# A change to a kernel

A Trainium2 kernel in Tile for eight cores. Each change is traced through the code before it is run; then its result is given, and at the end why.

## The inputs

From the reference program:

~~~python
D_MODEL = 1024
BATCH = 1
SEQ = 512
DEPTH = 2
GRID_W = 64
CTX_LEN = 256
HEAD_DIM = 64
N_HEADS = D_MODEL // HEAD_DIM
A_HEADS = 3 * N_HEADS // 8
A_KV = 2
B_HEADS = N_HEADS // 4
C_HEADS = N_HEADS - A_HEADS - B_HEADS
C_KV = 2
MIX_WIDTH = N_HEADS * HEAD_DIM
WINDOW = 128
A_BLOCK = 128
NA_KH = 8
NA_KW = 16
NA_QCOLS = 16
NA_SLAB = NA_QCOLS + NA_KW
C_BLOCK = 128
FFN_HIDDEN = ((8 * D_MODEL + 3 * 256 - 1) // (3 * 256)) * 256
ROPE_THETA = 10000.0
EPS = 1e-6
NEG_INF = -1e30
_IN_WIDTHS = (A_HEADS * HEAD_DIM, A_KV * HEAD_DIM, A_KV * HEAD_DIM,
              B_HEADS * HEAD_DIM, B_HEADS * HEAD_DIM, B_HEADS * HEAD_DIM,
              C_HEADS * HEAD_DIM, C_KV * HEAD_DIM, C_KV * HEAD_DIM)
IN_WIDTH = sum(_IN_WIDTHS)
IN_SPLIT_POINTS = tuple(int(v) for v in np.cumsum(_IN_WIDTHS)[:-1])
kernel_name = 'hymba_style_diffusion_hybrid_block'
_drawn_inputs = setup_float32
def setup_float32(seed: int = 0) -> dict:
    key = jax.random.key(0)
    ks = jax.random.split(key, 17)
    f32 = jnp.float32
    def nrm(k, shape, s):
        return jax.random.normal(k, shape, f32) * s
    return {
        'x': nrm(ks[0], (BATCH, SEQ, D_MODEL), 1.0),
        'c': nrm(ks[1], (BATCH, D_MODEL), 1.0),
        'ctx': nrm(ks[2], (BATCH, CTX_LEN, D_MODEL), 1.0),
        'c_ctx': nrm(ks[3], (D_MODEL,), 1.0),
        'w_mod': nrm(ks[4], (DEPTH, D_MODEL, 6 * D_MODEL), 0.5 * D_MODEL ** -0.5),
        'b_mod': nrm(ks[5], (DEPTH, 6 * D_MODEL), 0.01),
        'norm_attn': 1.0 + nrm(ks[6], (DEPTH, D_MODEL), 0.01),
        'norm_ffn': 1.0 + nrm(ks[7], (DEPTH, D_MODEL), 0.01),
        'w_in': nrm(ks[8], (DEPTH, D_MODEL, IN_WIDTH), D_MODEL ** -0.5),
        'qk_norm': 1.0 + nrm(ks[9], (DEPTH, 6, HEAD_DIM), 0.01),
        'sink': nrm(ks[10], (DEPTH, A_HEADS), 0.5),
        'rpb': nrm(ks[11], (DEPTH, B_HEADS, 2 * NA_KH - 1, 2 * NA_KW - 1), 0.1),
        'w_out': nrm(ks[12], (DEPTH, MIX_WIDTH, D_MODEL), MIX_WIDTH ** -0.5),
        'w_gate': nrm(ks[13], (DEPTH, D_MODEL, FFN_HIDDEN), D_MODEL ** -0.5),
        'w_up': nrm(ks[14], (DEPTH, D_MODEL, FFN_HIDDEN), D_MODEL ** -0.5),
        'w_down': nrm(ks[15], (DEPTH, FFN_HIDDEN, D_MODEL), FFN_HIDDEN ** -0.5),
    }
def setup_float32(seed=0):
    import zlib
    import numpy as np
    out = dict(_drawn_inputs(seed))
    spreads = {}
    factors = {'b_mod': 4.519, 'norm_attn': 8.0, 'norm_ffn': 8.0, 'qk_norm': 8.0, 'sink': 8.0, 'rpb': 8.0}
    for name, (base, spread) in spreads.items():
        noise = np.random.default_rng([zlib.crc32(name.encode()), seed]).standard_normal(out[name].shape)
        drawn = base * np.exp(spread * noise) if base else spread * noise
        out[name] = __import__('jax').numpy.asarray(drawn.astype(out[name].dtype))
    for name, factor in factors.items():
        out[name] = (out[name] * factor).astype(out[name].dtype)
    return out
def setup_inputs():
    return {k: jnp.asarray(v).astype(jnp.bfloat16) for k, v in setup_float32(0).items()}
~~~

## The kernel

This version passes the check below.

~~~python
import numpy as np
import ml_dtypes
import concourse.bass as bass
from concourse import mybir
AF = mybir.ActivationFunctionType
OP = mybir.AluOpType
AX = mybir.AxisListType.X
bf = mybir.dt.bfloat16
f16 = mybir.dt.float16
f32 = mybir.dt.float32
f32r = mybir.dt.float32r
ALL = ("core_a", "core_b", "hbm")
GROUPS = [list(range(8))]
NEG = -1e30
EPS = 1e-6
HT = (128, 128, 96)
def input_shard_spec():
    return {
        "w_gate": (None, None, ALL),
        "w_up": (None, None, ALL),
        "w_down": (None, ALL, None),
    }
def _tables():
    p = np.arange(128)
    d = p % 64
    q = (p // 64) * 64 + 63 - d
    cb = np.zeros((128, 384), np.float32)
    cb[:, 0:128] = np.eye(128)
    cb[:, 128:256] = 1.0
    cb[p, 256 + q] = 1.0
    cf = np.zeros((128, 256), np.float32)
    for m in range(128):
        if m % 64 < 32:
            cf[m + 32, m] = -1.0
        else:
            cf[m - 32, m] = 1.0
    cf[:, 128:256] = (p[:, None] // 64) == (p[None, :] // 64)
    t = np.arange(512)
    inv = 10000.0 ** (-np.arange(16, dtype=np.float32) / 16)
    ang = np.concatenate([(t // 64)[:, None] * inv, (t % 64)[:, None] * inv], -1).astype(np.float32)
    cs = np.zeros((3, 128, 1024), np.float32)
    cs[0, :, :512] = np.cos(ang)[:, d % 32].T
    cs[0, :, 512:] = np.sin(ang)[:, d % 32].T
    cs[1, :, :512] = 1.0
    cs[2] = cs[0]
    c = np.arange(896)
    bb = np.zeros((3, 128, 896), np.float32)
    bb[0] = np.where(np.abs(c[None] - 384 - q[:, None]) <= 128, 0, NEG)
    ws = np.clip(q % 64 - 8, 0, 48)[:, None]
    kc = (c % 64)[None]
    bb[1] = np.where((kc >= ws) & (kc < ws + 16), 0, NEG)
    pc = np.zeros((8, 128, 16), np.float32)
    for r in range(8):
        ty = 0 if r < 3 else (1 if r < 5 else 2)
        for l in range(2):
            pc[r, l * 6 + 2 * ty, l * 2] = 0.125
            pc[r, l * 6 + 2 * ty + 1, l * 2 + 1] = 1.0
            for h in range(2):
                if ty == 0:
                    pc[r, l * 6 + 2 * r + h, 4 + l * 2 + h] = 1.0
                else:
                    pc[r, :, 8 + l * 2 + h] = NEG
        pc[r, :, 12] = 1.0 if ty == 1 else 0.0
    b16 = ml_dtypes.bfloat16
    return cb.astype(b16), np.eye(128).astype(np.float16), cf, cs, bb.astype(b16), pc
def kernel(tc, ins, outs):
    nc = tc.nc
    V, A, T, G = nc.vector, nc.scalar, nc.tensor, nc.gpsimd
    cb_n, i16_n, cf_n, cs_n, bb_n, pc_n = _tables()
    cb_d = nc.inline_tensor(cb_n, "tcb")
    i16_d = nc.inline_tensor(i16_n, "ti16")
    cf_d = nc.inline_tensor(cf_n, "tcf")
    cs_d = nc.inline_tensor(cs_n, "tcs")
    bb_d = nc.inline_tensor(bb_n, "tbb")
    pc_d = nc.inline_tensor(pc_n, "tpc")
    pid = nc.sync.partition_id()
    memo = {}
    def table(vals):
        v = vals[0]
        for i in range(1, 8):
            if vals[i] != vals[i - 1]:
                if i not in memo:
                    memo[i] = pid >= i
                v = memo[i] * (vals[i] - vals[i - 1]) + v
        return v
    Q0 = [0, 128, 256, 640, 768, 1408, 1536, 1664]
    K0 = [384, 384, 448, 896, 1024, 1792, 1792, 1856]
    K1 = [384, 448, 448, 960, 1088, 1792, 1856, 1856]
    V0 = [512, 512, 576, 1152, 1280, 1920, 1920, 1984]
    V1 = [512, 576, 576, 1216, 1344, 1920, 1984, 1984]
    TYPE = [0, 0, 0, 1, 1, 2, 2, 2]
    from contextlib import ExitStack
    with ExitStack() as st:
        st.enter_context(nc.allow_non_contiguous_dma(reason="small tables"))
        P = st.enter_context(tc.sbuf_pool(name="pers", bufs=1))
        W = st.enter_context(tc.sbuf_pool(name="work", bufs=1))
        W2 = st.enter_context(tc.sbuf_pool(name="work2", bufs=2))
        W3 = st.enter_context(tc.sbuf_pool(name="work3", bufs=3))
        W4 = st.enter_context(tc.sbuf_pool(name="work4", bufs=4))
        DR = st.enter_context(tc.tile_pool(name="dram", bufs=1, space=bass.MemoryType.DRAM))
        PS = st.enter_context(tc.psum_pool(name="ps1", bufs=8))
        sync = nc.sync.dma_start
        def bank(dt=f32, n=512):
            return PS.tile([128, n], dt, name="bank", tag="bank")
        def pt(shape, dt, name, tag=None):
            return P.tile(shape, dt, name=name, tag=tag or name)
        st.enter_context(tc.manual_schedule(engines={
            mybir.EngineType.PE, mybir.EngineType.DVE, mybir.EngineType.Activation, mybir.EngineType.SP}))
        A.preload_act_table_set("natural_log_exp_and_others")
        def krows(ap):
            return ap.rearrange("(k p) c -> p k c", p=128)
        crow = pt([16, 128], bf, "crow")
        sync(out=crow[0:8, :], in_=ins["c"][0, :].rearrange("(k p) -> k p", p=128))
        nc.scalar.dma_start(out=crow[8:16, :], in_=ins["c_ctx"][:].rearrange("(k p) -> k p", p=128))
        brow = pt([96, 128], bf, "brow")
        nc.scalar.dma_start(out=brow[:], in_=ins["b_mod"][:, :].rearrange("l (j p) -> (l j) p", p=128))
        grow = pt([32, 128], bf, "grow")
        nc.scalar.dma_start(out=grow[0:16, :], in_=ins["norm_attn"][:, :].rearrange("l (j p) -> (l j) p", p=128))
        nc.scalar.dma_start(out=grow[16:32, :], in_=ins["norm_ffn"][:, :].rearrange("l (j p) -> (l j) p", p=128))
        cb = pt([128, 384], bf, "cb")
        sync(out=cb[:], in_=cb_d[:, :])
        i16 = pt([128, 128], f16, "i16")
        sync(out=i16[:], in_=i16_d[:, :])
        xa = [pt([128, 2, 1024], bf, f"xa{s}", f"x{s}") for s in range(3)]
        wm0 = pt([128, 8, 256], bf, "wm0", "wm0")
        def xsrc(s):
            src = ins["ctx"][0] if s == 2 else ins["x"][0, 256 * s:256 * s + 256]
            return src.rearrange("(t p) d -> p t d", p=128)
        sync(out=xa[2][:], in_=xsrc(2))
        sync(out=wm0[:], in_=krows(ins["w_mod"][0])[:, :, bass.ds(pid * 256, 256)])
        sync(out=xa[0][:], in_=xsrc(0))
        def load_win(l):
            w = pt([128, 8, 384], bf, f"win{l}")
            src = krows(ins["w_in"][l])
            for h in range(2):
                queue(w[:, 4 * h:4 * h + 4, 0:128], src[:, 4 * h:4 * h + 4, bass.ds(table(Q0), 128)])
            for i, tb in enumerate((K0, K1, V0, V1)):
                queue(w[:, :, 128 + 64 * i:192 + 64 * i], src[:, :, bass.ds(table(tb), 64)])
            return w
        pending = []
        def queue(dst, src):
            pending.append((dst, src))
        def feed(gate, n=1):
            for i in range(min(n, len(pending))):
                dst, src = pending.pop(0)
                if i == 0:
                    e = dst
                    while len(e.shape) > 2:
                        e = e[:, 0]
                    V.tensor_copy(e[0:1, 0:1], gate)
                sync(out=dst, in_=src)
        win = [load_win(0)]
        for dst, src in pending[0:2]:
            sync(out=dst, in_=src)
        del pending[0:2]
        pc = pt([128, 16], f32, "pc")
        sync(out=pc[:], in_=pc_d[bass.ds(pid, 1)].rearrange("o p f -> (o p) f"))
        qkrow = pt([12, 64], bf, "qkrow")
        sync(out=qkrow[:], in_=ins["qk_norm"][:, :, :].rearrange("l j d -> (l j) d"))
        sinkc = pt([12, 1], bf, "sinkc")
        sync(out=sinkc[:], in_=ins["sink"][:, :].rearrange("l h -> (l h)").unsqueeze(1))
        rrow = pt([60, 31], bf, "rrow")
        for l in range(2):
            sync(out=rrow[30 * l:30 * l + 30, :],
                 in_=ins["rpb"][l, bass.ds(table([0, 0, 0, 0, 2, 2, 2, 2]), 2)].rearrange("h r j -> (h r) j"))
        queue(xa[1][:], xsrc(1))
        cf = pt([128, 256], f32, "cf")
        queue(cf[:], cf_d[:, :])
        zd = DR.tile([60, 128], bf, name="zd")
        braw = []
        def load_bias(l):
            w = pt([128, 29, 64], bf, f"braw{l}", ("braw", "wm0")[l])
            for up in range(2):
                base = zd[:]
                src = bass.AP(base.tensor, base.offset + (30 * l + 1 - up) * 128,
                              [[1, 64], [128, 29], [1, 64]])
                queue(w[64 * up:64 * up + 64], src)
            braw.append(w)
        cs = pt([128, 1024], f32, "cs")
        queue(cs[:], cs_d[bass.ds(table(TYPE), 1)].rearrange("o p f -> (o p) f"))
        load_bias(0)
        bb = pt([128, 896], bf, "bb")
        queue(bb[:], bb_d[bass.ds(table(TYPE), 1)].rearrange("o p f -> (o p) f"))
        wm1 = pt([128, 8, 512], bf, "wm1", "wm")
        for h in range(2):
            queue(wm1[:, 4 * h:4 * h + 4], krows(ins["w_mod"][0])[:, 4 * h:4 * h + 4, bass.ds(pid * 512 + 2048, 512)])
        xrow = [pt([32, 1024], bf, f"xrow{s}", ("x3", "xr1", "xr2")[s]) for s in range(3)]
        for s, src in ((2, ins["ctx"][0, bass.ds(pid * 32, 32)]), (0, ins["x"][0, bass.ds(pid * 32, 32)]),
                       (1, ins["x"][0, bass.ds(pid * 32 + 256, 32)])):
            queue(xrow[s][:], src)
        def load_out(l):
            w = pt([128, 8, 1024], bf, f"wout{l}", "wout")
            for h in range(8):
                queue(w[:, h, :], ins["w_out"][l, 128 * h:128 * h + 128])
            return w
        def load_ffn(l):
            g = pt([128, 8, 352], bf, f"wg{l}")
            u = pt([128, 8, 352], bf, f"wu{l}")
            for w, n in ((g, "w_gate"), (u, "w_up")):
                for h in range(2):
                    queue(w[:, 4 * h:4 * h + 4], krows(ins[n][l])[:, 4 * h:4 * h + 4])
            d = pt([128, 3, 1024], bf, f"wd{l}")
            for h in range(2):
                queue(d[:, h, :], ins["w_down"][l, 128 * h:128 * h + 128])
            queue(d[0:96, 2, :], ins["w_down"][l, 256:352])
            return g, u, d
        wout = [load_out(0)]
        wffn = [load_ffn(0)]
        I = cb[:, 0:128]
        ONES = cb[:, 128:256]
        J = cb[:, 256:384]
        epsc = pt([128, 1], f32, "epsc")
        V.memset(epsc[:], EPS)
        sg = pt([16, 128], f32, "sg")
        cc_ = pt([16, 128], f32, "cclamp")
        V.tensor_scalar(cc_[:], crow[:], -40.0, None, OP.max)
        A.activation(sg[:], cc_[:], AF.Exp, scale=-1.0)
        A.activation(sg[:], sg[:], AF.Ln, bias=1.0)
        A.activation(sg[:], sg[:], AF.Exp, scale=-1.0)
        sc = pt([16, 128], f32, "sc")
        V.tensor_tensor(sc[:], cc_[:], sg[:], OP.mult)
        sch = pt([16, 128], bf, "sch")
        V.tensor_copy(sch[:], sc[:])
        scl = pt([16, 128], bf, "scl")
        V.tensor_tensor(scl[:], sc[:], sch[:], OP.subtract)
        b = bank()
        T.matmul(b[:, 0:16], lhsT=sch[:], rhs=I[0:16, 0:16], start=True, stop=True)
        T.matmul(b[:, 16:32], lhsT=scl[:], rhs=I[0:16, 0:16], start=True, stop=True)
        sc4 = pt([128, 8, 4], bf, "sc4")
        V.tensor_copy(sc4[:].rearrange("p k (c s) -> p c s k", c=2),
                      b[:, 0:32].rearrange("p (c s k) -> p c s k", c=2, s=2))
        def gather(dst, src, ns, stream):
            with tc.collective(replica_groups=GROUPS, shared_outs=[dst], sems=1, stream=stream) as cc:
                inc = cc.remote_dma_broadcast_einops(dst, src, remote_sem=cc.sems[0], repeat="R p f -> S p R f")
                cc.wait_inc(cc.sems[0], inc, acquire=[dst], expected_ns=ns)
        def a2a(dst, src, pat, ns, stream):
            with tc.collective(replica_groups=GROUPS, shared_outs=[dst], sems=1, stream=stream) as cc:
                inc = cc.remote_dma_broadcast_einops(dst, src, remote_sem=cc.sems[0], rearrange=pat)
                cc.wait_inc(cc.sems[0], inc, acquire=[dst], expected_ns=ns)
        vecs = pt([128, 128], f32, "vecs")
        def modulation(w, nj, tag, l, v0, nfeed=0):
            b = bank()
            for j in range(nj):
                for k in range(8):
                    T.matmul(b[:, 4 * j:4 * j + 4], lhsT=w[:, k, j * 128:(j + 1) * 128], rhs=sc4[:, k, :],
                             start=(k == 0), stop=(k == 7))
            m4 = pt([128, nj, 4], f32, f"m4{tag}")
            V.tensor_copy(m4[:], b[:, 0:4 * nj].rearrange("p (j s) -> p j s", j=nj))
            mine = pt([128, nj, 2], f32, f"mmine{tag}")
            V.tensor_tensor(mine[:], m4[:, :, 0:2], m4[:, :, 2:4], OP.add)
            feed(mine[0:1, 0, 0:1], nfeed)
            allm = pt([128, 8, 2 * nj], f32, f"mall{tag}")
            gather(allm[:], mine[:].rearrange("p j s -> p (j s)"), 1000, "m")
            yield
            mv = pt([128, 2, nj, 8], f32, f"mv{tag}")
            bv = vecs[:, 48 * l + 8 * v0:48 * l + 8 * v0 + 8 * nj].unsqueeze(1).broadcast_to([128, 2, 8 * nj])
            V.tensor_tensor(mv[:].rearrange("p s v d -> p s (v d)"),
                            allm[:].rearrange("p r (j s) -> p s (r j)", s=2), bv, OP.add)
            for v, off in ((1, 96), (4, 112)):
                if v0 <= v < v0 + nj:
                    gv = vecs[:, off + 8 * l:off + 8 * l + 8].unsqueeze(1).broadcast_to([128, 2, 8])
                    V.scalar_tensor_tensor(mv[:, :, v - v0, :], mv[:, :, v - v0, :], 1.0, gv, OP.add, OP.mult)
            for v in range(nj):
                M[l, v0 + v] = mv[:, :, v, :]
            yield
        M = {}
        def mvec(l, s, v):
            return M[l, v][:, s // 2, :]
        def bc(ap, n=32):
            return ap.unsqueeze(2).broadcast_to([128, 8, n])
        def warm(n):
            b = bank()
            for _ in range(n):
                T.matmul(b[:, 0:384], lhsT=ONES, rhs=cb[:, 0:384], start=True, stop=True)
        mod_a = modulation(wm0, 2, "a", 0, 0, 5)
        ss = pt([128, 6], f32, "ss")
        rf = pt([128, 6], f32, "rf")
        xh = [pt([128, 2, 1024], f16, f"xh{s}", ("wg1", "wu1", "wd1")[s]) for s in range(3)]
        h0 = [None] * 3
        def square(s):
            for t in range(2):
                jk = W.tile([128, 1024], bf, name=f"junk{t}", tag=("yo", "junk")[t])
                i = 2 * s + t
                if t:
                    A.activation(jk[:], xa[s][:, t, :], AF.Square, accum_out=ss[:, i:i + 1])
                else:
                    V.tensor_tensor_reduce(jk[:], xa[s][:, t, :], xa[s][:, t, :], 1.0, 0.0, OP.mult, OP.add,
                                           accum_out=ss[:, i:i + 1])
        def rstd(s):
            c2 = slice(2 * s, 2 * s + 2)
            A.activation(rf[:, c2], ss[:, c2], AF.Ln, scale=1.0 / 1024, bias=epsc[:, 0:1])
            A.activation(rf[:, c2], rf[:, c2], AF.Exp, scale=-0.5)
        def scale(s):
            for t in range(2):
                i = 2 * s + t
                V.tensor_scalar(xh[s][:, t, :], xa[s][:, t, :], rf[:, i:i + 1], None, OP.mult)
        hb = {}
        def flip(s):
            hb[s] = []
            for d4 in range(2):
                b = bank(f16, 1024)
                for dd in range(4):
                    for t in range(2):
                        o = 256 * dd + 128 * t
                        T.transpose(b[:, o:o + 128], xh[s][:, t, 512 * d4 + 128 * dd:512 * d4 + 128 * dd + 128], i16[:])
                hb[s].append(b)
        def first_h(s):
            h0[s] = W4.tile([128, 8, 256], f16, name=f"h0{s}", tag="hg")
            for d4 in range(2):
                b = hb[s][d4]
                for dd in range(4):
                    k = 4 * d4 + dd
                    gn, sh = mvec(0, s, 1)[:, k:k + 1], mvec(0, s, 0)[:, k:k + 1]
                    if d4:
                        A.activation(h0[s][:, k, :], b[:, 256 * dd:256 * dd + 256], AF.Identity, scale=gn, bias=sh)
                    else:
                        V.tensor_scalar(h0[s][:, k, :], b[:, 256 * dd:256 * dd + 256], gn, sh, OP.mult, OP.add)
        square(2)
        rstd(2)
        scale(2)
        next(mod_a)
        b = bank()
        T.matmul(b[:, 0:96], lhsT=brow[:], rhs=I[0:96, 0:96], start=True, stop=True)
        T.matmul(b[:, 96:128], lhsT=grow[:], rhs=I[0:32, 0:32], start=True, stop=True)
        flip(2)
        square(0)
        V.tensor_copy(vecs[:], b[:, 0:128])
        warm(3)
        rstd(0)
        scale(0)
        selb = pt([12, 8], bf, "selb")
        G.tensor_copy(selb[:], pc[0:12, 0:8])
        qk2 = pt([12, 2, 64], bf, "qk2")
        G.tensor_copy(qk2[:], qkrow[:].unsqueeze(1).broadcast_to([12, 2, 64]))
        sk2 = pt([12, 128], bf, "sk2")
        G.tensor_copy(sk2[:], sinkc[:].broadcast_to([12, 128]))
        gq = pt([128, 4], f32, "gq")
        sink = pt([128, 4], f32, "sinkt")
        nsink = pt([128, 4], f32, "nsink")
        def small_vectors():
            b = bank()
            T.matmul(b[:, 0:4], lhsT=qk2[:].rearrange("p a b -> p (a b)"), rhs=selb[:, 0:4], start=True, stop=True)
            T.matmul(b[:, 4:8], lhsT=sk2[:], rhs=selb[:, 4:8], start=True, stop=True)
            V.tensor_copy(gq[:], b[:, 0:4])
            V.tensor_tensor(sink[:], b[:, 4:8], pc[:, 8:12], OP.add)
            V.tensor_scalar(nsink[:], sink[:], -1.0, None, OP.mult)
        Qz = [[pt([128, 256], f32r, f"Qz{s}{j}") for j in range(2)] for s in range(3)]
        for s in range(3):
            G.memset(Qz[s][0][64:128, :].bitcast(f32), 0.0)
            G.memset(Qz[s][1][0:64, :].bitcast(f32), 0.0)
        Kh = [pt([128, 768], f32r, f"Kh{j}") for j in range(2)]
        KROW = (64, 0)
        for j in range(2):
            G.memset(Kh[j][64 - 64 * j:128 - 64 * j, :].bitcast(f32), 0.0)
            G.memset(Kh[j][KROW[j]:KROW[j] + 1, :].bitcast(f32), 1.0)
        Vt = pt([128, 6, 2, 65], f16, "Vt")
        G.memset(Vt[:, :, :, 64:65], 1.0)
        zt = pt([60, 128], bf, "zt")
        G.memset(zt[:], 0.0)
        G.tensor_scalar(zt[:, 48:79], rrow[:], pc[0:60, 12:13], None, OP.mult)
        sync(out=zd[:], in_=zt[:])
        bias = []
        def make_bias(l):
            bt = pt([128, 2, 896], bf, f"bias{l}")
            for h in range(2):
                (V if l else G).tensor_tensor(bt[:, h, :], braw[l][:, 15 * h:15 * h + 14, :].rearrange("p r c -> p (r c)"), bb[:], OP.add)
            bias.append(bt)
        Rm = pt([128, 128], f32r, "Rm")
        BLK = pt([128, 128], f32r, "BLK")
        xT = [pt([128, 8, 32], f32, f"xT{s}") for s in range(3)]
        def load_residual():
            for s in (2, 0, 1):
                b = bank(bf, 1024)
                for k in range(8):
                    T.transpose(b[:, 32 * k:32 * k + 32], xrow[s][:, 128 * k:128 * k + 128], I[0:32, 0:32])
                A.copy(xT[s][:].rearrange("p a b -> p (a b)"), b[:, 0:256])
        H = [None] * 3
        def norm_gather(l, s, vg):
            gain, shift = mvec(l, s, vg + 1), mvec(l, s, vg)
            sq = W2.tile([128, 8, 32], bf, name="sq")
            A.activation(sq[:], xT[s][:], AF.Square)
            gx = W2.tile([128, 8, 32], f32, name="gx")
            V.tensor_tensor(gx[:], xT[s][:], bc(gain), OP.mult)
            yield
            b = bank()
            for k in range(8):
                T.matmul(b[:, 0:32], lhsT=ONES, rhs=sq[:, k, :], start=(k == 0), stop=(k == 7))
            rs = W2.tile([128, 32], f32, name="rs")
            A.activation(rs[:], b[:, 0:32], AF.Ln, scale=1.0 / 1024, bias=epsc[:, 0:1])
            A.activation(rs[:], rs[:], AF.Exp, scale=-0.5)
            yield
            V.tensor_tensor(gx[:], gx[:], rs[:].unsqueeze(1).broadcast_to([128, 8, 32]), OP.mult)
            h = W2.tile([128, 8, 32], f16, name="h")
            V.tensor_tensor(h[:], gx[:], bc(shift), OP.add)
            hg = W4.tile([128, 8, 8, 32], f16, name="hg", tag="hg")
            gather(hg[:].rearrange("p r k t -> p r (k t)"), h[:].rearrange("p k t -> p (k t)"), 3000, f"s{s}")
            H[s] = hg
        def rhs_of(hg, k):
            return hg[:, k, :] if len(hg.shape) == 3 else hg[:, :, k, :]
        def proj(l, o, hg, c0):
            for k in range(8):
                T.matmul(o, lhsT=win[l][:, k, c0:c0 + 128], rhs=rhs_of(hg, k), start=(k == 0), stop=(k == 7))
        def qkv(l, s, hg, only_kv=False):
            a0 = 256 if only_kv else 0
            sl = slice(a0, 512)
            b = bank()
            if not only_kv:
                proj(l, b[:, 0:256], hg, 0)
            proj(l, b[:, 256:512], hg, 128)
            sq = W2.tile([128, 512], f32r, name="qsq")
            tg = W2.tile([128, 512], f32r, name="tg")
            def square_heads():
                A.activation(sq[:, sl], b[:, sl], AF.Square)
            def gain_heads():
                for w in range(1 if only_kv else 0, 2):
                    o, i, g = tg[:, 256 * w:256 * w + 256], b[:, 256 * w:256 * w + 256], gq[:, 2 * l + w:2 * l + w + 1]
                    if l == 0 and s != 1:
                        V.tensor_scalar(o, i, g, None, OP.mult)
                    else:
                        A.activation(o, i, AF.Identity, scale=g)
            if l == 0 and s == 2:
                gain_heads()
                square_heads()
            else:
                square_heads()
                gain_heads()
            yield
            bv = bank()
            proj(l, bv[:, 0:256], hg, 256)
            vf = W2.tile([128, 256], f16, name="vf")
            A.copy(vf[:], bv[:, 0:256])
            yield
            b2 = bank()
            T.matmul(b2[:, sl], lhsT=BLK[:], rhs=sq[:, sl], start=True, stop=True)
            rs = W2.tile([128, 512], f32, name="qrs")
            A.activation(rs[:, sl], b2[:, sl], AF.Ln, scale=1.0 / 64, bias=epsc[:, 0:1])
            A.activation(rs[:, sl], rs[:, sl], AF.Exp, scale=-0.5)
            y = tg[:].bitcast(f32)
            if s < 2:
                b3 = bank()
                T.matmul(b3[:, sl], lhsT=Rm[:], rhs=tg[:, sl], start=True, stop=True)
                nw = 1 if only_kv else 2
                def r3(ap):
                    return ap.rearrange("p (w t) -> p w t", w=nw)
                def tb(c):
                    return cs[:, c + 256 * s:c + 256 * s + 256].unsqueeze(1).broadcast_to([128, nw, 256])
                t1 = W2.tile([128, 512], f32, name="rt1")
                V.tensor_tensor(r3(t1[:, sl]), r3(y[:, sl]), tb(0), OP.mult)
                t2 = W.tile([128, 512], f32, name="rt2")
                V.tensor_tensor(r3(t2[:, sl]), r3(b3[:, sl]), tb(512), OP.mult)
                V.tensor_tensor(t1[:, sl], t1[:, sl], t2[:, sl], OP.add)
                y = t1[:]
            yield
            bt = bank(f16, 1024)
            for t in range(2):
                T.transpose(bt[:, 128 * t:128 * t + 128], vf[:, 128 * t:128 * t + 128], i16[:])
            V.tensor_copy(Vt[:, 2 * s:2 * s + 2, :, 0:64], bt[:, 0:256].rearrange("p (t h d) -> p t h d", t=2, h=2))
            for j in range(2):
                p = slice(64 * j, 64 * j + 64)
                V.tensor_tensor(Kh[j][p, 256 * s:256 * s + 256], y[p, 256:512], rs[p, 256:512], OP.mult)
            if only_kv:
                return
            yield
            for j in range(2):
                p = slice(64 * j, 64 * j + 64)
                V.tensor_tensor(Qz[s][j][p, :], y[p, 0:256], rs[p, 0:256], OP.mult)
        FEEDS = ({(1, 0): 4, (1, 1): 3}, {(0, 0): 1, (0, 1): 2, (1, 0): 2, (1, 1): 2})
        KEYS = ((0, 1, 2, 3, 4, 5), (0, 1, 2, 3, 4, 5), (4, 5))
        def clear_rows():
            for s in range(2):
                for j in range(2):
                    V.memset(Qz[s][j][KROW[j]:KROW[j] + 1, :].bitcast(f32), 0.0)
        PTs, pss, oAs = {}, {}, [None] * 3
        def head(l, s, j):
            keys = KEYS[s]
            nk = len(keys)
            sk = 2 * l + j
            nm = W4.tile([128, 2, 2], f32, name="nm")
            ng = W4.tile([128, 2], bf, name="ng")
            qs = [Qz[s][j][:, 128 * t:128 * t + 128] for t in range(2)]
            def scores(o, t, ks):
                T.matmul(o, lhsT=qs[t], rhs=Kh[j][:, 256 * ks:256 * ks + 256], start=True, stop=(ks == 2))
                if ks < 2:
                    c = 384 - 256 * s - 128 * t + 256 * ks
                    T.matmul(o, lhsT=J, rhs=bias[l][:, j, c:c + 256], start=False, stop=True)
            if s < 2:
                for t in range(2):
                    b = bank()
                    scores(b[:, 0:256], t, 0)
                    scores(b[:, 256:512], t, 2)
                    V.tensor_reduce(nm[:, 0, t:t + 1], b[:], AX, OP.max, negate=True)
                yield
            b = bank()
            for t in range(2):
                scores(b[:, 256 * t:256 * t + 256], t, 1 if s < 2 else 2)
            V.tensor_reduce(nm[:, 1, :], b[:].rearrange("p (t k) -> p t k", t=2), AX, OP.max, negate=True)
            if s < 2:
                V.scalar_tensor_tensor(ng[:], nm[:, 0, :], nsink[:, sk:sk + 1], nm[:, 1, :], OP.min, OP.min)
            else:
                V.tensor_scalar(ng[:], nm[:, 1, :], nsink[:, sk:sk + 1], None, OP.min)
            feed(nm[0:1, 1, 0:1], FEEDS[l].get((s, j), 0))
            yield
            rb = bank()
            kr = slice(KROW[j], KROW[j] + 1)
            for t in range(2):
                T.matmul(rb[kr, 128 * t:128 * t + 128], lhsT=ng[:, t:t + 1], rhs=I, start=True, stop=True)
            yield
            (A.copy if s == 2 or (s, j) == (0, 0) else V.tensor_copy)(Qz[s][j][kr, :], rb[kr, 0:256])
            yield
            PT = W3.tile([128, 6, 256], f16, name="PT")
            for k2 in range(nk // 2):
                b = bank()
                for kk in range(2):
                    k = keys[2 * k2 + kk]
                    o = b[:, 256 * kk:256 * kk + 256]
                    T.matmul(o, lhsT=Kh[j][:, 128 * k:128 * k + 128], rhs=Qz[s][j][:], start=True, stop=(k >= 4))
                    if k < 4:
                        for t in range(2):
                            c = 384 - 256 * s - 128 * t + 128 * k
                            T.matmul(o[:, 128 * t:128 * t + 128], lhsT=bias[l][:, j, c:c + 128], rhs=J,
                                     start=False, stop=(t == 1))
                A.activation(PT[:, 2 * k2:2 * k2 + 2, :].rearrange("p a b -> p (a b)"), b[:], AF.Exp)
            ps_ = W2.tile([128, 2], f32, name=f"psk{j}")
            A.activation(ps_[:], ng[:], AF.Exp, bias=sink[:, sk:sk + 1])
            pss[s, j] = ps_
            PTs[s, j] = PT
        def values(l, s):
            keys = KEYS[s]
            nk = len(keys)
            O = W2.tile([128, 2, 2, 64], f16, name="O")
            b = bank()
            for j in range(2):
                for t in range(2):
                    o = b[:, 65 * (2 * j + t):65 * (2 * j + t) + 65]
                    for ki, k in enumerate(keys):
                        T.matmul(o, lhsT=PTs[s, j][:, ki, 128 * t:128 * t + 128], rhs=Vt[:, k, j, :],
                                 start=(ki == 0), stop=(ki == nk - 1))
            ov = b[:, 0:260].rearrange("p (j t d) -> p j t d", j=2, d=65)
            rc = W2.tile([128, 2, 2], f32, name="rc")
            for j in range(2):
                V.tensor_tensor(rc[:, j, :], ov[:, j, :, 64], pss[s, j][:], OP.add)
            V.reciprocal(rc[:], rc[:])
            for j in range(2):
                V.tensor_tensor(O[:, :, j, :], ov[:, j, :, 0:64], rc[:, j, :].unsqueeze(2).broadcast_to([128, 2, 64]), OP.mult)
            yield
            b = bank(f16, 1024)
            for t in range(2):
                T.transpose(b[:, 128 * t:128 * t + 128], O[:, t].rearrange("p j d -> p (j d)"), i16[:])
            oT = W2.tile([128, 256], f16, name="oT")
            V.tensor_copy(oT[:], b[:, 0:256])
            oA = W2.tile([128, 8, 32], f16, name="oA")
            a2a(oA[:], oT[:], "R p (S f) -> S p R f", 2000, f"s{s}")
            oAs[s] = oA
        def out_proj(l, s):
            oA = oAs[s]
            b = bank()
            for k in range(8):
                for r in range(8):
                    T.matmul(b[:, 32 * k:32 * k + 32], lhsT=wout[l][:, r, k * 128:(k + 1) * 128], rhs=oA[:, r, :],
                             start=(r == 0), stop=(r == 7))
            yield
            add_residual(l, s, b, 2)
            yield from norm_gather(l, s, 3)
        def add_residual(l, s, b, v, dst=None):
            t = W2.tile([128, 8, 32], f32, name="go")
            V.tensor_tensor(t[:], b[:, 0:256].rearrange("p (k t) -> p k t", k=8), bc(mvec(l, s, v)), OP.mult)
            V.tensor_tensor((dst or xT[s])[:], xT[s][:], t[:], OP.add)
        turn = [0]
        RC = [None] * 3
        def ffn(l, s):
            hg = H[s]
            wg, wu, wd = wffn[l]
            act = W2.tile([128, 3, 256], bf, name="act")
            chain = []
            def activate():
                m, h, b, gc, e = chain.pop(0)
                gs = W.tile([128, 256], f32, name="gs")
                V.tensor_tensor(gs[0:h], gc[0:h], e[0:h], OP.mult)
                V.tensor_tensor(act[0:h, m, :], b[0:h, 0:256], gs[0:h], OP.mult)
            for m in range(3):
                h = HT[m]
                bg, bu = bank(), bank()
                def mm(b, w):
                    for k in range(8):
                        T.matmul(b[0:h, 0:256], lhsT=w[:, k, 128 * m:128 * m + h], rhs=rhs_of(hg, k),
                                 start=(k == 0), stop=(k == 7))
                mm(bg, wg)
                e = W2.tile([128, 256], f32, name="se")
                gc = W2.tile([128, 256], f32, name="gc")
                V.tensor_scalar(gc[0:h], bg[0:h, 0:256], -40.0, None, OP.max)
                A.activation(e[0:h], gc[0:h], AF.Exp, scale=-1.0)
                A.activation(e[0:h], e[0:h], AF.Ln, bias=1.0)
                A.activation(e[0:h], e[0:h], AF.Exp, scale=-1.0)
                yield
                mm(bu, wu)
                chain.append((m, h, bu, gc, e))
                if m:
                    activate()
                feed(gc[0:1, 0:1], 1 if s == 1 else 2)
                yield
            turn[0] += 1
            last = l == 1 and s == 1
            tags = [f"x{turn[0] % 2}", f"x{2 + turn[0] % 2}"]
            if last:
                part = [pt([128, 8, 4, 32], bf, f"partl{i}", ("x1", "xr1")[i]) for i in range(2)]
            else:
                part = [pt([128, 8, 8, 32], bf, f"part{turn[0]}", tags[0])]
            bs = [bank() for _ in range(4)]
            def down(k, m):
                h = HT[m]
                o = bs[k // 2][:, 256 * (k % 2):256 * (k % 2) + 256]
                T.matmul(o, lhsT=wd[0:h, m, k * 128:(k + 1) * 128], rhs=act[0:h, m, :],
                         start=(m == 0), stop=(m == 2))
            for k in range(0, 8, 2):
                down(k, 0)
                down(k, 1)
            activate()
            feed(act[0:1, 1, 0:1], 1 if s == 1 else 2)
            yield
            for k2 in range(4):
                down(2 * k2, 2)
                for m in range(3):
                    down(2 * k2 + 1, m)
                src = bs[k2][:].rearrange("p (k r t) -> p r k t", k=2, r=8)
                if last:
                    dst = part[k2 // 2][:, :, 2 * (k2 % 2):2 * (k2 % 2) + 2, :]
                else:
                    dst = part[0][:, :, 2 * k2:2 * k2 + 2, :]
                if k2 % 2:
                    A.copy(dst, src)
                else:
                    V.tensor_copy(dst, src)
                if last and k2 % 2:
                    i = k2 // 2
                    rec = pt([128, 8, 128], bf, f"recl{i}", ("x3", "xr2")[i])
                    a2a(rec[:], part[i][:].rearrange("p r k t -> p r (k t)"), "R p S f -> S p R f", 2000, f"s{i + 1}")
                    RC[s] = (RC[s] or []) + [rec] if i else [rec]
                if k2 == 1:
                    yield
            if not last:
                rec = pt([128, 8, 256], bf, f"rec{turn[0]}", tags[1])
                a2a(rec[:], part[0][:].rearrange("p r k t -> p r (k t)"), "R p S f -> S p R f", 3000, f"s{s}")
                RC[s] = rec
        def last_sum():
            s, b = 1, [bank() for _ in range(2)]
            yo = W.tile([32, 1024], bf, name="yo")
            ks = [slice(4 * i, 4 * i + 4) for i in range(2)]
            for i in range(2):
                for r in range(8):
                    T.matmul(b[i][:, 0:128], lhsT=I, rhs=RC[s][i][:, r, :], start=(r == 0), stop=(r == 7))
            bt = []
            for i in range(2):
                t = W2.tile([128, 4, 32], f32, name="got", tag="go")
                V.tensor_tensor(t[:], b[i][:, 0:128].rearrange("p (k t) -> p k t", k=4),
                                mvec(1, s, 5)[:, ks[i]].unsqueeze(2).broadcast_to([128, 4, 32]), OP.mult)
                xo = W2.tile([128, 4, 32], bf, name="xol", tag="sq")
                V.tensor_tensor(xo[:], xT[s][:, ks[i], :], t[:], OP.add)
                bt.append(bank(bf, 1024))
                for k in range(4):
                    T.transpose(bt[i][0:32, 128 * k:128 * k + 128], xo[:, k, :], I)
            for i in range(2):
                V.tensor_copy(yo[:, 512 * i:512 * i + 512], bt[i][0:32, 0:512])
                ya = pt([32, 8, 512], bf, f"yal{i}", ("wm", "wout")[i])
                gather(ya[:], yo[:, 512 * i:512 * i + 512], 2500, f"s{i + 1}")
                sync(out=outs[0][0, 256 * s:256 * s + 256, 512 * i:512 * i + 512].rearrange("(r p) f -> p r f", p=32),
                     in_=ya[:])
        def ffn_sum(l, s):
            rec = RC[s]
            b = bank()
            for r in range(8):
                T.matmul(b[:, 0:256], lhsT=I, rhs=rec[:, r, :], start=(r == 0), stop=(r == 7))
            yield
            if l == 0:
                add_residual(l, s, b, 5)
                yield from norm_gather(1, s, 0)
                return
            xo = W2.tile([128, 8, 32], bf, name="xo")
            add_residual(l, s, b, 5, xo)
            yield
            b = bank(bf, 1024)
            for k in range(8):
                T.transpose(b[0:32, 128 * k:128 * k + 128], xo[:, k, :], I)
            yo = W.tile([32, 1024], bf, name="yo")
            V.tensor_copy(yo[:], b[0:32, :])
            ya = pt([32, 8, 1024], bf, f"ya{s}", "wout")
            gather(ya[:], yo[:], 3500, "s0")
            sync(out=outs[0][0, 256 * s:256 * s + 256].rearrange("(r p) f -> p r f", p=32), in_=ya[:])
        live = {}
        def go(name, make=None, n=1):
            if name not in live:
                live[name] = make()
            for _ in range(n):
                if next(live[name], "end") == "end":
                    del live[name]
                    return
        def Hd(l, s, j, n=1):
            go(("h", s, j), lambda: head(l, s, j), n)
        def Va(l, s):
            go(("v", s), lambda: values(l, s))
        def Qk(l, s, n=1):
            go(("q", s), lambda: qkv(l, s, h0[s] if l == 0 else H[s], l == 1 and s == 2), n)
        def Op(l, s):
            go(("o", s), lambda: out_proj(l, s))
        def Ff(l, s, n=1):
            for _ in range(n):
                i = steps.get((l, s), 0)
                steps[l, s] = i + 1 + (i < 6 and i % 2 == 0)
                go(("f", s), lambda: ffn(l, s), steps[l, s] - i)
        steps = {}
        def Fh(l, s):
            steps[l, s] = steps.get((l, s), 0) + 1
            go(("f", s), lambda: ffn(l, s))
        def Su(l, s):
            go(("s", s), lambda: ffn_sum(l, s))
        flip(0)
        next(mod_a)
        first_h(2)
        first_h(0)
        small_vectors()
        feed(h0[2][0:1, 7, 0:1], 10)
        G.tensor_copy(BLK[:], cf[:, 128:256])
        G.tensor_copy(Rm[:], cf[:, 0:128])
        square(1)
        Qk(0, 2, 2)
        rstd(1)
        scale(1)
        Qk(0, 0)
        flip(1)
        first_h(1)
        feed(h0[0][0:1, 7, 0:1], 8)
        Qk(0, 0, 2)
        Qk(0, 2)
        Qk(0, 1, 2)
        Qk(0, 0)
        Qk(0, 2, 2)
        Hd(0, 2, 0)
        Hd(0, 2, 1)
        Qk(0, 1)
        Hd(0, 2, 0, 2)
        Hd(0, 2, 1, 2)
        mod_b = modulation(wm1, 4, "b", 0, 2)
        next(mod_b)
        wm2 = pt([128, 8, 768], bf, "wm2", "wm")
        for h in range(8):
            queue(wm2[:, h:h + 1], krows(ins["w_mod"][1])[:, h:h + 1, bass.ds(pid * 768, 768)])
        win.append(load_win(1))
        load_bias(1)
        make_bias(0)
        Hd(0, 2, 0)
        Hd(0, 2, 1)
        Qk(0, 1)
        Qk(0, 0)
        load_residual()
        Hd(0, 0, 0)
        def attend(l, mid=lambda i: None):
            Hd(l, 0, 0)
            Qk(l, 1)
            mid(0)
            Hd(l, 0, 1, 2)
            mid(1)
            Hd(l, 0, 0, 2)
            Hd(l, 1, 0)
            Hd(l, 0, 0)
            Hd(l, 0, 1, 2)
            Hd(l, 1, 0)
            Hd(l, 1, 1)
            Hd(l, 0, 1)
            Hd(l, 1, 0, 2)
            Hd(l, 1, 1)
            mid(2)
            Hd(l, 1, 0)
            Hd(l, 1, 1)
            mid(3)
            Hd(l, 1, 1)
            Va(l, 0)
            mid(4)
            Hd(l, 1, 1)
            Va(l, 0)
            mid(5)
            Va(l, 1)
            Op(l, 0)
            Va(l, 1)
            Op(l, 0)
        def mid0(i):
            if i < 2:
                Va(0, 2)
                return
            if i == 2:
                next(mod_b)
            Op(0, 2)
        attend(0, mid0)
        Op(0, 0)
        Op(0, 0)
        feed(oAs[0][0:1, 0, 0:1], 1)
        Ff(0, 2)
        Ff(0, 2)
        Op(0, 1)
        Op(0, 1)
        wout.append(load_out(1))
        Fh(0, 2)
        Op(0, 1)
        Fh(0, 2)
        Op(0, 1)
        Ff(0, 2, 3)
        wffn.append(load_ffn(1))
        Ff(0, 0)
        clear_rows()
        mod_c = modulation(wm2, 6, "c", 1, 0)
        next(mod_c)
        Ff(0, 0, 2)
        Su(0, 2)
        next(mod_c)
        Su(0, 2)
        Ff(0, 0)
        Su(0, 2)
        Fh(0, 1)
        Su(0, 2)
        Fh(0, 1)
        Ff(0, 0, 2)
        Ff(0, 1, 2)
        Su(0, 0)
        Ff(0, 1)
        Su(0, 0)
        Ff(0, 1)
        Su(0, 0)
        Su(0, 0)
        Ff(0, 1)
        make_bias(1)
        Qk(1, 2, 4)
        Su(0, 1)
        Su(0, 1)
        Su(0, 1)
        Qk(1, 0)
        Su(0, 1)
        Qk(1, 0, 4)
        feed(Qz[0][1][0:1, 0:1], 4)
        warm(4)
        Qk(1, 1, 2)
        Hd(1, 0, 0)
        Qk(1, 1, 2)
        attend(1)
        Op(1, 0)
        Op(1, 0)
        feed(oAs[0][0:1, 0, 0:1], 99)
        warm(10)
        Ff(1, 0)
        Op(1, 1)
        Op(1, 1)
        Fh(1, 0)
        Op(1, 1)
        Fh(1, 0)
        Ff(1, 0)
        Op(1, 1)
        Ff(1, 0, 3)
        Ff(1, 1)
        Fh(1, 1)
        Su(1, 0)
        Su(1, 0)
        Fh(1, 1)
        Su(1, 0)
        Ff(1, 1, 4)
        warm(4)
        last_sum()
        assert not live, live
~~~

## The check

Each version is built for the chip and then run in the instruction-level simulator with its race detector on. The run must end, and the outputs must be finite and agree with the reference within bounds. A version can fail by a data race, a semaphore race, a deadlock, NaN or inf, wrong values, a read of memory that it has not written, or a refusal by the build. The simulator fills memory that was never written with NaN and refuses most reads of bytes that still belong to an earlier tile. Tile gives a tile its slot at its first write; tiles of one tag take their slots in the order in which the code first writes them, while other ready work may be reordered; a deadlock over slots is found when the kernel is built.

## Change 1, to the kernel above

~~~diff
--- before.py
+++ after.py
@@ -408,7 +408,9 @@
                 proj(l, b[:, 0:256], hg, 0)
             proj(l, b[:, 256:512], hg, 128)
             sq = W2.tile([128, 512], f32r, name="qsq")
-            tg = W2.tile([128, 512], f32r, name="tg")
+            early = dict(tag="PT") if l == 0 and s == 2 else {}
+            pool = W3 if early else W2
+            tg = pool.tile([128, 512], f32r, name="tg", **early)
             def square_heads():
                 A.activation(sq[:, sl], b[:, sl], AF.Square)
             def gain_heads():
@@ -418,6 +420,7 @@
                         V.tensor_scalar(o, i, g, None, OP.mult)
                     else:
                         A.activation(o, i, AF.Identity, scale=g)
+            yield
             if l == 0 and s == 2:
                 gain_heads()
                 square_heads()
@@ -432,7 +435,7 @@
             yield
             b2 = bank()
             T.matmul(b2[:, sl], lhsT=BLK[:], rhs=sq[:, sl], start=True, stop=True)
-            rs = W2.tile([128, 512], f32, name="qrs")
+            rs = pool.tile([128, 512], f32, name="qrs", **early)
             A.activation(rs[:, sl], b2[:, sl], AF.Ln, scale=1.0 / 64, bias=epsc[:, 0:1])
             A.activation(rs[:, sl], rs[:, sl], AF.Exp, scale=-0.5)
             y = tg[:].bitcast(f32)
@@ -721,23 +724,19 @@
         G.tensor_copy(BLK[:], cf[:, 128:256])
         G.tensor_copy(Rm[:], cf[:, 0:128])
         square(1)
-        Qk(0, 2, 2)
+        Qk(0, 2, 3)
         rstd(1)
         scale(1)
-        Qk(0, 0)
+        Qk(0, 0, 2)
         flip(1)
         first_h(1)
         feed(h0[0][0:1, 7, 0:1], 8)
         Qk(0, 0, 2)
         Qk(0, 2)
-        Qk(0, 1, 2)
+        Qk(0, 1, 3)
         Qk(0, 0)
-        Qk(0, 2, 2)
-        Hd(0, 2, 0)
-        Hd(0, 2, 1)
+        Qk(0, 2)
         Qk(0, 1)
-        Hd(0, 2, 0, 2)
-        Hd(0, 2, 1, 2)
         mod_b = modulation(wm1, 4, "b", 0, 2)
         next(mod_b)
         wm2 = pt([128, 8, 768], bf, "wm2", "wm")
@@ -746,51 +745,63 @@
         win.append(load_win(1))
         load_bias(1)
         make_bias(0)
-        Hd(0, 2, 0)
-        Hd(0, 2, 1)
         Qk(0, 1)
+        warm(6)
         Qk(0, 0)
-        load_residual()
         Hd(0, 0, 0)
+        Qk(0, 2)
         def attend(l, mid=lambda i: None):
             Hd(l, 0, 0)
+            mid(0)
+            Hd(l, 0, 0, 2)
             Qk(l, 1)
-            mid(0)
-            Hd(l, 0, 1, 2)
+            Hd(l, 0, 1)
+            Hd(l, 0, 0)
+            Hd(l, 0, 1)
             mid(1)
-            Hd(l, 0, 0, 2)
             Hd(l, 1, 0)
-            Hd(l, 0, 0)
             Hd(l, 0, 1, 2)
             Hd(l, 1, 0)
             Hd(l, 1, 1)
             Hd(l, 0, 1)
+            mid(2)
             Hd(l, 1, 0, 2)
             Hd(l, 1, 1)
-            mid(2)
+            mid(3)
             Hd(l, 1, 0)
             Hd(l, 1, 1)
-            mid(3)
-            Hd(l, 1, 1)
-            Va(l, 0)
             mid(4)
             Hd(l, 1, 1)
             Va(l, 0)
             mid(5)
+            Hd(l, 1, 1)
+            Va(l, 0)
+            mid(6)
             Va(l, 1)
             Op(l, 0)
+            Op(l, 0)
             Va(l, 1)
-            Op(l, 0)
         def mid0(i):
-            if i < 2:
+            if i == 0:
+                Hd(0, 2, 0)
+                Hd(0, 2, 1)
+            elif i == 1:
+                Hd(0, 2, 0, 2)
+                Hd(0, 2, 1, 2)
+                Hd(0, 2, 0)
+                Hd(0, 2, 1)
+                load_residual()
                 Va(0, 2)
-                return
-            if i == 2:
-                next(mod_b)
-            Op(0, 2)
+            elif i == 2:
+                Va(0, 2)
+            else:
+                if i == 3:
+                    next(mod_b)
+                Op(0, 2)
         attend(0, mid0)
         Op(0, 0)
         Op(0, 0)
+        warm(4)
         feed(oAs[0][0:1, 0, 0:1], 1)
         Ff(0, 2)
         Ff(0, 2)
@@ -826,23 +837,26 @@
         Su(0, 0)
         Ff(0, 1)
         make_bias(1)
-        Qk(1, 2, 4)
-        Su(0, 1)
+        Qk(1, 2, 5)
+        warm(6)
         Su(0, 1)
         Su(0, 1)
         Qk(1, 0)
         Su(0, 1)
-        Qk(1, 0, 4)
+        Qk(1, 0, 2)
+        Su(0, 1)
+        Qk(1, 0, 3)
         feed(Qz[0][1][0:1, 0:1], 4)
         warm(4)
-        Qk(1, 1, 2)
+        Qk(1, 1, 3)
         Hd(1, 0, 0)
         Qk(1, 1, 2)
+        warm(8)
         attend(1)
         Op(1, 0)
         Op(1, 0)
         feed(oAs[0][0:1, 0, 0:1], 99)
-        warm(10)
+        warm(18)
         Ff(1, 0)
         Op(1, 1)
         Op(1, 1)
~~~

### Trace

1. The diff, hunk by hunk.
 - `qkv`: for layer 0, s=2, `tg` moves from `W2` to `W3` under tag "PT".
 - `qkv`: a new `yield` sits between the projection into `b` and the square/gain reads.
 - `qkv`: `rs` follows `tg` into tag "PT".
 - Startup: `Qk` counts change, and the s=2 heads leave it.
 - `warm(6)` is added, `load_residual` moves, and the last `Qk(0, 2)` comes after `Hd(0, 0, 0)`.
 - `attend` is reordered with seven `mid` calls, and `mid0` is rewritten.
 - `warm` calls are added, layer 1's `Qk` calls are re-counted, and a `Su(0, 1)` call moves.

2. Does every generator still finish? `qkv` now has six steps: projection, square/gain, V, `rs`, Kh/Vt, Qz. With `only_kv` it has five.
 - (0,2): 3+1+1+1 = 6. (0,0): 2+2+1+1 = 6. (0,1): 3+1+1, plus one in `attend`, = 6.
 - (1,2): 5. (1,0): 1+2+3 = 6. (1,1): 3+2+1 = 6.
 - `Su(0, 1)`: two, one, one = 4, as `ffn_sum` needs.
 
 All of them reach "end".

3. Head steps: five for s<2, four for s=2.
 - (0,0): one before `attend`, then 1+2+1 = 5.
 - (0,1): 1+1+2+1 = 5. (1,0): 1+1+2+1 = 5. (1,1): five single calls.
 - (2,j): one in `mid(0)`, then 2+1 in `mid(1)` = 4.
 - `Va(0, 2)`: `mid(1)` and `mid(2)` = 2. `Op(0, 2)`: mids 3 to 6 = 4.
 - `Op(l, 0)`: two inside `attend` and two after = 4.
 
 `assert not live` holds.

4. Are operands written before they are read?
 - `Hd(0, 0, 0)` step 1 scores ks=0 and ks=2, so it needs Kh columns 0:256 and 512:768. `Qk(0, 0)` and `Qk(0, 2)` step 5 precede it, and so does Qz[0].
 - Its second step needs Kh columns 256:512. The second single `Qk(0, 1)` writes them after `make_bias(0)`, before that head.
 - Qz[2] is written by the `Qk(0, 2)` just before `attend`; `mid(0)` reads it afterwards.
 - Qz[1] is written by `Qk(l, 1)`, before `Hd(l, 1, 0)`.
 - `values(0, 2)` reads Vt blocks 4 and 5, written at startup.
 
 Each read has its writer.

5. Does the moved `load_residual` still precede the first use of `xT`? The first use is `add_residual` in step 2 of `Op(0, 2)`, at `mid(4)`; the load is in `mid(1)`. The xrow DMAs were fed earlier: 30 entries remain after the two direct pops, and feeds of 5+10+8 = 23 cover four win pieces, xa1, cf, cs, two braw, bb, two wm1, three xrow (15 so far) and the eight wout pieces. `next(mod_b)` at i=3 sets `M[0, 2]` before `mid(4)` uses it. Both close.

6. Tag "PT", three slots: `PT` is 6*256*2 = 3072 B and the new tiles 512*4 = 2048 B, so the tag does not grow. First writes run tg(2), rs(2), PT(0,0), PT(2,0), PT(2,1), PT(0,1), PT(1,0), PT(1,1). The first three fill the slots. PT(2,0) and PT(2,1) need tg and rs free; their last readers are the Qz products in the final `Qk(0, 2)`, before `attend`.
 
 PT(0,1) needs a fourth slot while PT(0,0) is live. `Va(0, 2)` step 1 at the end of `mid(1)` reads PT(2,0) and PT(2,1) for the last time, and PT(0,1) is written after that, in the `Hd(l, 0, 1)` before `mid(2)`. A slot is then free. Only strict rotation would hand it PT(0,0)'s slot and close a cycle; slots come from a free pool at the first write, so the released ones serve. PT(1,0) takes the other released slot. PT(1,1) follows `Va(l, 0)` step 1, which reads PT(0,0) and PT(0,1). Layer 1 has three live at most before `Va(1, 0)`.

7. Other `W2` tags in startup: could `vf`, two slots, deadlock? vf(2) and vf(0) are written first. vf(1) is written in `Qk(0, 1, 3)`, before either transpose in program order. ACT waits at `A.copy(vf[:], ...)`. PE continues: its V projection for s=1 needs only h0[1], then come the transposes of vf(0) and vf(2). Those read values ACT already produced and a free bank, so a slot is released without anything behind the stalled copy. `qsq`(1) needs the slot of qsq(0) or qsq(2), which the BLK matmuls of `Qk(0, 0)` and `Qk(0, 2)` step 4 have already read. `tg`, `qrs` and `rt1` now serve only s=0 and s=1 in layer 0. The wait is finite.

8. `psk0` order is (0,0), (2,0), (1,0) in two slots. (2,0) is read by `Va(0, 2)` before (1,0) is written. `psk1` order is (2,1), (0,1), (1,1), equally safe. `nm` and `ng` have four slots: (0,0), (2,0), (2,1) and (0,1) fill them. (1,0) starts after `mid(1)`, when nm(0,0) has been consumed, and its `ng` comes after (0,0)'s final Exp. No forward wait.

9. PSUM: the new yield keeps `b` alive for one more step. Startup calls such as `Qk(0, 2, 3)` cross it at once. In layer 1, `Qk(1, 0)` leaves one bank open over a `Su` step that uses at most two. Each `warm` takes one bank and only writes it with start=True and stop=True. Eight banks suffice. The Trainium skill's collision rule is per bank and quadrant; live tiles have separate banks and the rotation waits are generated.

10. Row trick: `clear_rows()` still follows all layer-0 heads and precedes layer-1 scores. The max row is copied into Qz after a head's score steps and before its PT matmuls. Kh and Vt rewrites by `Qk(1, 2, 5)` come after all layer-0 `Va`. Values keep their meaning.

11. Types: `V.tensor_scalar` writes f32r `tg` in SBUF, read through the f32 bitcast on VectorE, which is plain SBUF access. Collectives on each stream keep their order: a2a s2, a2a s0, the norm gather on s2, a2a s1. No semaphore changes.

12. Weighing: counts, writers and slots all close. The riskiest access is PT(0,1) in the shared tag; `Va(0, 2)` at the end of `mid(1)` frees its slot beforehand. The remaining doubt is slot selection under a nearly full tag. The forecast is that the version passes.

Verdict before the run: it passes the check (chance of passing: 87 in 100).

### Result

The version passed the check.

## Why change 1 passed

A near version deadlocked:

~~~text
concourse.bass_interp.DeadlockException: Deadlock detected!
Tile oA_1143 (needed by I-1145, InstRemoteDMABroadcastHostgenTriggerAnt from kernel.py::237) is waiting for a slot of tag 'oA' (without tag= or offset=, a tile's tag is its name) of pool 'work2' (bufs=2); all of that tag's slots are held by oA_1020, oA_825.
Tile qrs_533 (needed by I-534, InstActivation from kernel.py::437) is waiting for a slot of tag 'qrs' (without tag= or offset=, a tile's tag is its name) of pool 'work2' (bufs=2); all of that tag's slots are held by qrs_471, qrs_483.
If the tiles on a line above must be live at the same time, raise bufs= for their tag or give some of them another tag.
[cut]
~~~

From that version to this one:

~~~diff
--- before.py
+++ after.py
@@ -409,5 +409,7 @@
             proj(l, b[:, 256:512], hg, 128)
             sq = W2.tile([128, 512], f32r, name="qsq")
-            tg = W2.tile([128, 512], f32r, name="tg")
+            early = dict(tag="PT") if l == 0 and s == 2 else {}
+            pool = W3 if early else W2
+            tg = pool.tile([128, 512], f32r, name="tg", **early)
             def square_heads():
                 A.activation(sq[:, sl], b[:, sl], AF.Square)
@@ -434,5 +436,5 @@
             b2 = bank()
             T.matmul(b2[:, sl], lhsT=BLK[:], rhs=sq[:, sl], start=True, stop=True)
-            rs = W2.tile([128, 512], f32, name="qrs")
+            rs = pool.tile([128, 512], f32, name="qrs", **early)
             A.activation(rs[:, sl], b2[:, sl], AF.Ln, scale=1.0 / 64, bias=epsc[:, 0:1])
             A.activation(rs[:, sl], rs[:, sl], AF.Exp, scale=-0.5)
~~~

The place most likely to break is tag 'qrs' with its two slots. In startup `rs` is first written for s=0, then s=2, then s=1. The s=0 and s=2 tiles are last read by the `Qz` products, in `Qk(0, 0)` after `warm(6)` and `Qk(0, 2)` after `Hd(0, 0, 0)`. Both stand behind the second single `Qk(0, 1)`, whose `Kh` products on VectorE read the s=1 `rs`. With only two slots, the Ln writing that `rs` waits for a slot, the `Kh` products wait for the Ln, and the `Qz` products that would free a slot queue behind them under `manual_schedule`.

The near run shows it: "qrs_533 (needed by I-534, InstActivation ...)" waits while qrs_471 and qrs_483, by the order of first writes the s=0 and s=2 tiles, hold both slots. The oA line is likely downstream work stalled by it.

Here `rs = pool.tile([128, 512], f32, name="qrs", **early)` puts s=2 in tag "PT", leaving 'qrs' two tiles in layer 0. The earlier kernel ran its second `Qk(0, 2, 2)`, with the s=2 `Qz` product, before the s=1 `rs`. The rule, slots held until the last reader on an in-order engine, comes from the code and the message. "PT" itself stays free because `Va(0, 2)` in `mid(1)` precedes PT(0,1).

On a chip. No chip run of this version is shown, and a pass in the simulator leaves that open.

The trace in hindsight. The forecast was right. Step 6 decided it for tag "PT": eight first writes, three slots, and PT(0,1) placed after `Va(0, 2)` step 1. Step 7 states that `qrs` now serves "only s=0 and s=1 in layer 0", which is true, but it never follows the VectorE order that makes a third tile fatal, so the main risk is closed by a clause rather than a trace. The counts recompute: six and five `qkv` steps, 30 queued entries, 23 fed. "Eight banks suffice" in step 9 rests on no full count; the pass settles it for the build and simulator, as it does the slot-choice doubt.

To carry over. When calls of step-wise generators are reordered under a manual schedule, list for each tag the first writes and last readers in engine order, and check that no last reader queues behind an instruction waiting for the slot it would free.
